# A change to a kernel

A Trainium2 kernel in raw Bass for eight cores. Each change is traced through the code before it is run; then its result is given, and at the end why.

## The inputs

From the reference program:

~~~python
D_MODEL = 1024
BATCH = 4
SEQ = 8192
DEPTH = 1
CHUNK = 64
MIX_WIDTH = D_MODEL
CONV_WIDTH = D_MODEL // 2
CONV_HEADS = 8
CONV_K = 31
GMLP_WIDTH = D_MODEL // 2
GMLP_HEADS = 8
GMLP_HEAD_DIM = GMLP_WIDTH // GMLP_HEADS
GMLP_CHUNK = 2 * CHUNK
IN_WIDTH = 2 * CONV_WIDTH + 2 * GMLP_WIDTH
D_FF = 2816
FFN_CONV_K = 3
NORM_EPS = 1e-6
LN_EPS = 1e-5
kernel_name = "hybrid_conformer_gmlp_convffn_block"
def setup_inputs(seed: int = 0) -> dict:
    key = jax.random.key(seed)
    ks = jax.random.split(key, 24)
    f32 = jnp.float32
    nrm = lambda k, s, scale: jax.random.normal(k, s, f32) * scale
    L = DEPTH
    return {
        "x": jax.random.normal(ks[0], (BATCH, SEQ, D_MODEL), f32),
        "mix_norm_g": 1.0 + nrm(ks[1], (L, D_MODEL), 0.02),
        "w_in": nrm(ks[2], (L, D_MODEL, IN_WIDTH), D_MODEL ** -0.5),
        "b_in": nrm(ks[3], (L, IN_WIDTH), 0.02),
        "conv_a_w": nrm(ks[4], (L, CONV_K, CONV_WIDTH), CONV_K ** -0.5),
        "conv_a_b": nrm(ks[5], (L, CONV_WIDTH), 0.02),
        "ln_a_g": 1.0 + nrm(ks[6], (L, CONV_WIDTH), 0.02),
        "ln_a_b": nrm(ks[7], (L, CONV_WIDTH), 0.02),
        "ln_b_g": 1.0 + nrm(ks[8], (L, GMLP_WIDTH), 0.02),
        "ln_b_b": nrm(ks[9], (L, GMLP_WIDTH), 0.02),
        "w_spatial": nrm(ks[10], (L, GMLP_HEADS, GMLP_CHUNK, GMLP_CHUNK), GMLP_CHUNK ** -0.5),
        "b_spatial": 1.0 + nrm(ks[11], (L, GMLP_HEADS, GMLP_CHUNK), 0.02),
        "w_out": nrm(ks[12], (L, MIX_WIDTH, D_MODEL), MIX_WIDTH ** -0.5),
        "ffn_norm_g": 1.0 + nrm(ks[13], (L, D_MODEL), 0.02),
        "w_up": nrm(ks[14], (L, D_MODEL, 2 * D_FF), D_MODEL ** -0.5),
        "conv_f_w": nrm(ks[15], (L, FFN_CONV_K, 2 * D_FF), FFN_CONV_K ** -0.5),
        "conv_f_b": nrm(ks[16], (L, 2 * D_FF), 0.02),
        "w_down": nrm(ks[17], (L, D_FF, D_MODEL), D_FF ** -0.5),
        "final_norm_g": 1.0 + nrm(ks[18], (D_MODEL,), 0.02),
    }
~~~

## The kernel

This version passes the check below. Parts that the changes do not touch are left out, as marked.

~~~python
import numpy as np
from contextlib import ExitStack
import concourse.bass as bass
import concourse.mybir as mybir
from concourse.bass_utils import run_bass_kernel_spmd
F32 = mybir.dt.float32
BF16 = mybir.dt.bfloat16
AF = mybir.ActivationFunctionType
ALU = mybir.AluOpType
NCORES = 8
D = 1024
SEQ = 8192
TOK = 4096
HALO = 128
TT = 512
# ... lines 16 to 18 left out
KD = D // 128
RMS_EPS = 1e-6
LN_EPS = 1e-5
NSLOT = 4
NSET = 3
NX = 3
SLOT_EL = 4608
CONV_K = 31
NPH = 4
NSH = 9
MB = TT // NPH
# ... lines 30 to 37 left out
C_CFB = C_CFW + 132
C_HM = C_CFB + 44
C_EPSR = C_HM + 1
C_EPSL = C_EPSR + 1
NV = C_EPSL + 1
U_OUT, U_UP, U_DN, U_CV, NUNIT = 4, 6, 17, 25, 29
def unit_el(u):
    return 4096 if u < U_DN else 11 * 256 if u < U_CV else 4 * NSH * 128
def unit_of(item):
    s = item[0]
    if s in ("G", "V"):
        return item[2] // 2
    if s == "B":
        return 2
    if s == "U":
        return 3
    if s == "O":
        return U_OUT + item[2] // 4
    if s == "up":
        return U_UP + item[2] // 2
    if s == "dn":
        return U_DN + 2 * item[2] + item[3]
    if s == "C":
        return U_CV + item[2]
    return None
# ... lines 63 to 100 stand in the diff
    for f in range(1, nt + 1):
        m, t = f + 1, f + 2
        mix = m <= nt
        p += [("cor", f)] if f > 1 else []
        for j in range(NFC):
# ... lines 106 to 108 left out
            if f > 1:
# ... lines 110 to 115 left out
                elif j == 7 and t <= nt:
                    p += [("x", t)]
            if mix:
                p += {
                    0: [("G", m, 0), ("G", m, 1), ("sig", m, 0), ("sig", m, 1)],
                    1: [("V", m, 0), ("glu", m, 0)],
# ... lines 122 to 151 stand in the diff
                p += [("O", m, k), ("xa", m, k)]
                p += [("y1", t, (k,))] if t <= nt else []
            p += [("sq2", m)]
        p += [("dn", f, 2, 0)]
        if mix:
            p += [("st2", m), ("r2", m), ("y2", m)]
        p += [("dn", f, 2, 1), ("xd", f, 2), ("sq3", f, range(6)), ("dn", f, 3, 0), ("dn", f, 3, 1), ("xd", f, 3)]
    p += [("sq3", nt, (6, 7)), ("st3", nt), ("r3", nt)] + [("fin", nt, k) for k in range(KD)]
    return p
def unit_uses(plan):
    uses = []
    for it in plan:
        u = unit_of(it)
        if u is not None and (u, max(it[1], 1)) not in uses:
# ... lines 166 to 169 left out
    for it in plan:
        if it[0] == "up" and n == 8:
            i, n = 0, 4
        if it[0] in ("st1", "st2", "st3", "rs", "G", "V", "B", "U", "S", "C", "O", "ME", "bh"):
# ... lines 174 to 181 left out
def n_cv(m, c):
    return (2 * c + m if m < 2 else 4 * m + c) + 1
def n_o(m, k):
    return (8 * (k // 4) + 4 * m + k % 4 if m < 2 else 8 * m + k) + 1
def n_pair(f, j):
    return (f - 1) * NFC + j
# ... lines 188 to 194 stand in the diff
    vecs_d = dt("vecs", [128, NV], F32, kind="ExternalInput").ap()
    bv_d = dt("bv", [128, 512], F32, kind="ExternalInput").ap()
    wsT_d = dt("wsT", [128, 8, 128], F32, kind="ExternalInput").ap()
    mask_d = dt("maskT", [128, 128], F32, kind="ExternalInput").ap()
# ... lines 199 to 217 stand in the diff
        ring = [sb(f"ring{i}", [128, SLOT_EL], BF16) for i in range(NSLOT)]
        xbuf = [sb(f"xb{i}", [128, KD, TT], F32) for i in range(NX)]
        y = sb("y", [128, KD, TT], BF16)
# ... lines 221 to 227 stand in the diff
        vt = sb("vt", [128, 4, 512], F32)
        vb = sb("vb", [128, 4, 512], BF16)
        st_r = sb("st_r", [128, TT], F32)
        st_mu = sb("st_mu", [128, TT], F32)
        st_t = sb("st_t", [128, TT], F32)
        st_ra = sb("st_ra", [128, TT], F32)
        g = sb("g", [128, NFC, TT], BF16)
        acc = [sb(f"acc{i}", [128, 2, TT], F32) for i in range(NSET)]
# ... lines 236 to 240 left out
        bsb = sb("bsb", [128, 4, 128], F32)
        bv = sb("bv_s", [128, 512], F32)
        vecs = sb("vecs_s", [128, NV], F32)
        onesm = sb("onesm", [128, 128], BF16)
        ones5 = sb("ones5", [128, 128], BF16)
        half = sb("half", [128, 4], F32)
        bst = sb("bst", [128, 4, 6], F32)
# ... lines 248 to 254 stand in the diff
        cvh, cuh = (t[:].rearrange("x q c -> x c q") for t in (cvh_t, cuh_t))
        ych = sb("ych", [128, KD, 4], BF16)
        mxh = sb("mxh", [128, KD, 4], BF16)
        bagh = sb("bagh", [128, 1, 2], F32)
        rsbh = sb("rsbh", [128, 1], F32)
        ps = es.enter_context(nc.psum_tensor("ps", [128, 8, 512], F32))
        y1h = g[:, 0:2, :].rearrange("p a (b t) -> p (a b) t", t=128)
        vbh = g[:, 2:3, :]
        caw = acc[0][:].rearrange("p a t -> p (a t)")[:, 0:16 * NSH * NPH].rearrange("p (g d q) -> p g d q", g=16, d=NSH)
        wsT = acc[1][:].rearrange("p a (b t) -> p (a b) t", t=128)
        maskT = acc[2][:, 0, 0:128]
        same = acc[2][:, 0, 128:160]
        vth = acc[2][:, 1:2, :]
# ... lines 268 to 278 stand in the diff
        pe_up, pe_bh, pe_dh, pe_dn = sem("pe_up"), sem("pe_bh"), sem("pe_dh"), sem("pe_dn")
        a_q1, a_q2, a_q3 = sem("a_q1"), sem("a_q2"), sem("a_q3")
        a_r1, a_r2, a_r3 = sem("a_r1"), sem("a_r2"), sem("a_r3")
        a_th, a_gu, a_gv, a_yc, a_ra, a_mx = (sem("a_th"), sem("a_gu"), sem("a_gv"), sem("a_yc"), sem("a_ra"),
                                              sem("a_mx"))
        a_uv, a_uh, a_si, a_own = sem("a_uv"), sem("a_uh"), sem("a_si"), sem("a_own")
        d_on, d_bsb, d_y1, d_yh, d_y2, d_fin = (sem("d_on"), sem("d_bsb"), sem("d_y1"), sem("d_yh"), sem("d_y2"),
                                                sem("d_fin"))
        d_a, d_vt, d_bag, d_vl, d_mb = sem("d_a"), sem("d_vt"), sem("d_bag"), sem("d_vl"), sem("d_mb")
        d_cw, d_cc, d_hc, d_var, d_ln, d_xa = (sem("d_cw"), sem("d_cc"), sem("d_hc"), sem("d_var"), sem("d_ln"),
                                               sem("d_xa"))
        d_cg, d_cv, d_xd, d_own = sem("d_cg"), sem("d_cv"), sem("d_xd"), sem("d_own")
        p_ms, p_rs, p_add, p_g = sem("p_ms"), sem("p_rs"), sem("p_add"), sem("p_g")
        block = es.enter_context(nc.Block())
        vcol = lambda c: vecs[:, c:c + 1]
        slotv = lambda sl: ring[sl][:, 0:4096].rearrange("p (k e) -> p k e", k=KD)
        width1 = lambda m: HALO if m == 0 else TT
        acols = lambda m: slice(HALO - 32, HALO) if m == 0 else slice(0, TT)
        ocols = lambda m: slice(HALO - 4, HALO) if m == 0 else slice(0, TT)
# ... lines 298 to 304 stand in the diff
        cv_of = lambda m: cvh if m == 0 else vt
        cu_of = lambda m: cuh if m == 0 else cu
        yc_of = lambda m: ych if m == 0 else y1
        mx_of = lambda m: mxh if m == 0 else mx
        x_of = lambda m: xbuf[m % NX]
        ffn_bank = lambda n: 2 * (n % 2)
        ffn_no = lambda f, i: 26 * (f - 1) + i
        def unit_done(u, m):
            if u < 2:
                return pe_v, n_a(m, 2 * u + 1)
            if u == 2:
                return pe_b, n_v(m, 3)
            if u == 3:
                return pe_u, 4 * m + 4
            if u < U_UP:
                return pe_o, n_o(m, 4 * (u - U_OUT) + 3)
            if u < U_DN:
                j = 2 * (u - U_UP) + 1
                return (pe_bh, j + 1) if m == 1 else (pe_up, 2 * n_pair(m, j) + 2)
            if u < U_CV:
                s, h = divmod(u - U_DN, 2)
                return (pe_dh, 4 * (m - 1) + s + 1) if h == 0 else (pe_dn, 8 * (m - 1) + 2 * s + 2)
            return pe_c, n_cv(m, u - U_CV)
        def pe(e):
            started = set()
            held = {}
            def weights(it):
                key = (unit_of(it), max(it[1], 1))
# ... lines 333 to 342 stand in the diff
            def bank(b, sem_read, value):
                if b in held:
                    e.wait_ge(*held[b])
                held[b] = (sem_read, value)
                return ps[:, b, :]
            for it in plan:
                s, m = it[0], it[1]
                b0 = bank_no.get(it + (0,))
                if s in ("st1", "st2", "st3"):
                    ready, rd, done, n, W, src = {
# ... lines 353 to 361 left out
                    i.then_inc(done, 1)
# ... lines 363 to 370 left out
                elif s in ("G", "V", "U"):
# ... lines 372 to 374 left out
                    cols = ocols(m) if s == "U" else acols(m)
                    W = cols.stop - cols.start
                    rd, done = {"G": (a_th, pe_g), "V": (d_a, pe_v), "U": (a_gu, pe_u)}[s]
# ... lines 378 to 383 left out
                    i.then_inc(done, 1)
# ... lines 385 to 392 left out
                elif s == "S":
                    c = it[2]
                    e.wait_ge(d_vl, m + 1)
                    o = bank(b0, d_mb, 4 * m + c + 1)
                    t0 = 124 if m == 0 else 0
                    for b in range(1 if m == 0 else 4):
                        for hh in range(2):
                            h = 2 * c + hh
                            i = e.matmul(o[64 * hh:64 * hh + 64, b * 128:(b + 1) * 128 - t0],
                                         vb_of(m)[:, b, 64 * h:64 * h + 64], wsm[:, h, t0:], start=True, stop=True)
                    i.then_inc(pe_s, 1)
                elif s == "C":
# ... lines 405 to 411 stand in the diff
                            w = ring[sl][:, (q * NSH + d) * 128:(q * NSH + d + 1) * 128]
                            if m == 0:
                                out, col = o[:, q:q + 1], aph[:, 4 * ch + q, d - 1:d]
                            else:
                                out, col = o[:, q * MB:(q + 1) * MB], aph[:, 4 * ch + q, d:d + MB]
                            i = e.matmul(out, w, col, start=d == (1 if m == 0 else 0), stop=d == NSH - 1)
                    i.then_inc(pe_c, 1)
                elif s == "ME":
                    e.wait_ge(a_yc, 2 * m + 2)
                    for part in range(2):
                        o = bank(bank_no[it + (part,)], d_var, m + 1)
                        for c in range(4):
                            i = e.matmul(o[:, 0:no(m)], ones5[:], yc_of(m)[:, 4 * part + c, 0:no(m)],
                                         start=c == 0, stop=c == 3)
                    i.then_inc(pe_me, 1)
                elif s == "O":
                    k = it[2]
                    sv = slotv(weights(it))
                    if k == 0:
                        e.wait_ge(d_mb, 4 * m + 4)
# ... lines 432 to 479 left out
        def act(e):
            own = [0]
            def rsqrt(out, in_, eps, ready):
                own[0] += 1
                e.activation(out=out, in_=in_, func=AF.Ln, bias=vcol(eps), scale=1.0).then_inc(a_own, 1)
# ... lines 485 to 490 left out
            for it in plan:
                s, m = it[0], it[1]
                if s == "sq1":
# ... lines 494 to 497 left out
                    for k in range(KD):
                        if k % 4 == 0:
                            e.wait_ge(xl[m % NX][k // 4], 16 * (m // NX + 1))
                        i = e.activation(out=sq[:, k, 0:width1(m)], in_=x_of(m)[:, k, 0:width1(m)], func=AF.Square)
                    i.then_inc(a_q1, 1)
                elif s == "r1":
                    if m == 0:
                        e.wait_ge(cst, 16)
# ... lines 506 to 509 left out
                    else:
                        e.wait_ge(d_fin, 8 * (m - 3))
                    e.wait_ge(pe_r1, m + 1)
                    rsqrt(st_r[:, 0:width1(m)], ps[:, bank_no[("st1", m, 0)], 0:width1(m)], C_EPSR, a_r1)
                elif s == "sig":
# ... lines 515 to 518 left out
                    e.activation(out=th[c % 2][:, 0:na(m)], in_=ps[:, bank_no[("G", m, c, 0)], 0:na(m)],
                                 func=AF.Sigmoid, bias=vcol(C_BIN + 4 + c), scale=1.0).then_inc(a_th, 1)
                elif s == "gel":
# ... lines 522 to 525 left out
                    for c in it[3]:
                        e.wait_ge(pe_u, 4 * m + c + 1)
                        if m > 1 and c == 0:
                            e.wait_ge(a_mx, 4 * m)
                        e.activation(out=gu_of(m)[:, c, :], in_=ps[:, bank_no[("U", m, c, 0)], 0:no(m)],
                                     func=AF.Gelu, bias=vcol(C_BIN + 8 + c), scale=1.0).then_inc(a_gu, 1)
# ... lines 532 to 540 stand in the diff
                    for c in range(4) if m == 0 else (2 * h, 2 * h + 1):
                        src = cu_of(m)[:, c, :]
                        e.activation(out=yc_of(m)[:, c, :], in_=src, func=AF.Identity, bias=vcol(C_CB + c), scale=1.0)
                        i = e.activation(out=yc_of(m)[:, 4 + c, :], in_=src, func=AF.Square, bias=vcol(C_CB + c),
                                         scale=1.0)
                    i.then_inc(a_yc, 2 if m == 0 else 1)
# ... lines 547 to 549 left out
                elif s == "sil":
                    for c in range(4):
                        e.wait_ge(d_ln, 4 * m + c + 1)
# ... lines 553 to 560 stand in the diff
                    if m == 0:
                        e.wait_ge(pe_r1, min(nt, 2) + 1)
                    elif m == 1 or m == nt:
# ... lines 564 to 566 left out
                    for k in range(KD):
                        e.wait_ge(d_xa, n_o(m, k))
                        i = e.activation(out=sq[:, k, 0:no(m)], in_=x_of(m)[:, k, ocols(m)], func=AF.Square)
                    i.then_inc(a_q2, 1)
                elif s == "r2":
                    if m == 0:
                        e.wait_ge(d_y1, 8 * min(nt, 2) + 8)
# ... lines 574 to 577 left out
                    elif m > 2:
                        e.wait_ge(d_fin, 8 * (m - 2))
# ... lines 580 to 583 left out
                elif s == "up":
# ... lines 585 to 593 left out
                    e.activation(out=bbuf[q % 2][:], in_=ps[:, bb, :], func=AF.Identity, bias=0.0,
                                 scale=vcol(C_CFW + 44 + j)).then_inc(a_uv, 1)
                    e.wait_ge(pe_up, 2 * q + 2)
                    e.activation(out=acg[:, 1, :], in_=ps[:, bb + 1, :], func=AF.Identity,
                                 bias=vcol(C_CFB + NFC + j), scale=vcol(C_CFW + 88 + NFC + j)).then_inc(a_uv, 1)
# ... lines 599 to 615 left out
                elif s == "r3":
                    if m < nt:
                        e.wait_ge(d_y2, 8 * (m + 1))
                    elif nt > 1:
                        e.wait_ge(d_fin, 8 * (nt - 1))
                    e.wait_ge(pe_r3, m)
                    rsqrt(st_r[:], ps[:, bank_no[("st3", m, 0)], :], C_EPSR, a_r3)
        def dve(e):
# ... lines 624 to 643 left out
            for it in plan:
                s, m = it[0], it[1]
                if s == "y1":
# ... lines 647 to 649 left out
                    for k in it[2]:
                        e.scalar_tensor_tensor(out=y1_of(m)[:, k, :], in0=x_of(m)[:, k, 0:width1(m)],
                                               scalar=vcol(C_G1 + k), in1=st_r[:, 0:width1(m)],
                                               op0=ALU.mult, op1=ALU.mult).then_inc(d_y1, 1)
                elif s == "rs":
# ... lines 655 to 661 left out
                    mine(e.tensor_scalar(out=st_mu[:, 0:128], in0=ps[:, bank_no[("rs", c, 0)], 0:128], scalar1=512.0,
                                         scalar2=vcol(C_LBB + c), op0=ALU.mult, op1=ALU.mult))
                    own_done()
                    e.tensor_tensor(out=bsb[:, c, :], in0=bsb[:, c, :], in1=st_mu[:, 0:128],
                                    op=ALU.add).then_inc(d_bsb, 1)
                    e.wait_ge(d_bsb, c + 1)
                elif s == "glu":
                    c = it[2]
# ... lines 670 to 693 stand in the diff
                                    op=ALU.add).then_inc(d_vt, 1)
                elif s == "bn":
                    b = it[2]
# ... lines 697 to 701 left out
                elif s == "vln":
                    e.wait_ge(p_rs, m + 1)
                    bg, rs = (bagh, rsbh) if m == 0 else (bag, rsb)
# ... lines 705 to 710 left out
                elif s == "mb":
# ... lines 712 to 719 left out
                    else:
                        blk = lambda t: t.rearrange("p (b t) -> p b t", t=128)
                        mine(e.scalar_tensor_tensor(out=blk(tmp), in0=blk(pp), scalar=vcol(C_LBG + c),
                                                    in1=bsb[:, c:c + 1, :].to_broadcast([128, 4, 128]),
                                                    op0=ALU.mult, op1=ALU.add))
                    own_done()
                    e.tensor_tensor(out=mx_of(m)[:, 4 + c, :], in0=tmp, in1=gu_of(m)[:, c, :],
                                    op=ALU.mult).then_inc(d_mb, 1)
                elif s == "cw":
                    ch = it[1]
                    n = use_no[(U_CV + ch, 1)]
# ... lines 731 to 737 stand in the diff
                            out=w, in0=caw[:, 4 * ch + q, :, :].unsqueeze(3).to_broadcast([128, NSH, NPH, 32]),
                            in1=same.unsqueeze(1).unsqueeze(1).to_broadcast([128, NSH, NPH, 32]), op=ALU.mult)
                    i.then_inc(d_cw, 1)
                elif s == "cev":
                    ch = it[2]
                    e.wait_ge(pe_c, n_cv(m, ch))
                    if ch == 0:
                        e.wait_ge(d_vl, m + 1)
# ... lines 746 to 753 stand in the diff
                    mine(e.tensor_copy(out=st_mu[:, 0:W], in_=ps[:, bank_no[("ME", m, 0)], 0:W]))
                    own_done()
                    mine(e.tensor_tensor(out=st_t[:, 0:W], in0=st_mu[:, 0:W], in1=st_mu[:, 0:W], op=ALU.mult))
                    own_done()
                    e.tensor_tensor(out=st_t[:, 0:W], in0=ps[:, bank_no[("ME", m, 1)], 0:W], in1=st_t[:, 0:W],
                                    op=ALU.subtract).then_inc(d_var, 1)
# ... lines 760 to 769 stand in the diff
                    e.wait_ge(a_ra, m + 1)
                    for c in range(4):
                        e.wait_ge(d_own, own[0] - 3 + c)
                        e.tensor_tensor(out=cu_of(m)[:, c, :], in0=cu_of(m)[:, c, :], in1=st_ra[:, 0:W],
                                        op=ALU.mult).then_inc(d_ln, 1)
# ... lines 775 to 780 left out
                elif s == "y2":
                    e.wait_ge(a_r2, m + 1)
                    if m == 0:
# ... lines 784 to 788 left out
                        e.tensor_scalar(out=yh[:], in0=yh[:], scalar1=vcol(C_HM), scalar2=None,
                                        op0=ALU.mult).then_inc(d_yh, 1)
                    else:
                        for k in range(KD):
                            e.scalar_tensor_tensor(out=y[:, k, :], in0=x_of(m)[:, k, :], scalar=vcol(C_G2 + k),
                                                   in1=st_r[:], op0=ALU.mult, op1=ALU.mult).then_inc(d_y2, 1)
# ... lines 795 to 797 left out
                elif s == "up":
# ... lines 799 to 818 left out
                    e.scalar_tensor_tensor(out=acg[:, 1, 1:TT], in0=ps[:, bb + 1, 0:TT - 1], scalar=tap(1, 1),
                                           in1=acg[:, 1, 1:TT], op0=ALU.mult, op1=ALU.add).then_inc(d_cv, 1)
# ... lines 821 to 828 left out
                elif s == "fin":
                    k = it[2]
                    e.wait_ge(a_r3, m)
                    xk = x_of(m)[:, k, :]
                    e.scalar_tensor_tensor(out=xk, in0=xk, scalar=vcol(C_G3 + k), in1=st_r[:],
                                           op0=ALU.mult, op1=ALU.mult).then_inc(d_fin, 1)
        def pool(e):
            def gate(q, j):
                acg = acc[q % NSET]
# ... lines 838 to 851 stand in the diff
                    e.wait_ge(d_bag, n_v(m, nb - 1))
                    if m == 0:
                        e.wait_ge(p_ms, 1)
                    var = bg[:, :, 1]
                    e.tensor_scalar(out=var, in0=var, scalar1=LN_EPS, scalar2=1.0, op0=ALU.add,
                                    op1=ALU.mult).then_inc(p_ms, 1)
                    e.wait_ge(p_ms, m + 2)
                    e.tensor_tensor(out=rs[:], in0=var, in1=half[:, 0:nb], op=ALU.pow).then_inc(p_rs, 1)
                elif s == "up":
# ... lines 861 to 864 left out
                    e.tensor_tensor(out=ag[:, 1:TT], in0=ag[:, 1:TT], in1=bbuf[q % 2][:, 0:TT - 1],
                                    op=ALU.add).then_inc(p_add, 1)
                    if j > 0:
                        gate(q - 1, j - 1)
# ... lines 869 to 956 stand in the diff
        block.gpsimd(pool)
        block.sync(sp)
    return nc
def _host_inputs(x, mix_norm_g, w_in, b_in, conv_a_w, conv_a_b, ln_a_g, ln_a_b, ln_b_g, ln_b_b,
                 w_spatial, b_spatial, w_out, ffn_norm_g, w_up, conv_f_w, conv_f_b, w_down, final_norm_g):
    f = lambda v: np.asarray(v, dtype=np.float32)
    x = f(x)
    col = lambda v, n: f(v).reshape(n, 128).T
    vecs = np.zeros((128, NV), np.float32)
# ... lines 966 to 981 left out
    caw = np.zeros((NPH, 32, 16, NSH, NPH), np.float32)
# ... lines 983 to 989 left out
    def unit(mat, starts):
        cols = np.concatenate([np.arange(s, s + 128) for s in starts])
# ... lines 992 to 997 left out
    common = {
        "wio": wio, "wup": wup, "wdn": wdn,
        "bv": np.ascontiguousarray(np.broadcast_to(f(b_in[0])[None, 1536:2048], (128, 512))),
        "wsT": np.ascontiguousarray(f(w_spatial[0]).transpose(2, 0, 1)),
        "maskT": np.triu(np.ones((128, 128), np.float32)),
        "bs": np.ascontiguousarray(np.repeat(f(b_spatial[0]), 64, axis=0).reshape(4, 128, 128).transpose(1, 0, 2)),
        "caw": np.ascontiguousarray(caw.reshape(128, 16, NSH, NPH)),
        "same": np.tile(np.eye(32, dtype=np.float32), (NPH, 1)),
    }
    in_maps = []
# ... lines 1008 to 1021 stand in the diff
def kernel(**inputs):
    in_maps = _host_inputs(**inputs)
    nc = build_nc()
    res = run_bass_kernel_spmd(nc, in_maps, core_ids=list(range(NCORES)))
# ... lines 1026 to 1030 stand in the diff
~~~

## The check

Each version is built for the chip and then run in the instruction-level simulator with its race detector on. The run must end, and the outputs must be finite and agree with the reference within bounds. A version can fail by a data race, a semaphore race, a deadlock, NaN or inf, wrong values, a read of memory that it has not written, or a refusal by the build. The simulator fills memory that was never written with NaN and refuses most reads of bytes that still belong to an earlier tile.

## Change 1, to the kernel above

~~~diff
--- before.py
+++ after.py
@@ -63,38 +63,38 @@
 def make_plan(nt):
     p = []
     both = (0, 1)
-    p += [("sq1", 0), ("st1", 0), ("r1", 0), ("y1", 0, range(8)), ("sq1", 1), ("st1", 1), ("r1", 1), ("y1", 1, range(8))]
+    p += [("sq1", 0), ("st1", 0), ("r1", 0), ("y1", 0, range(8))]
+    p += [("rs", c) for c in range(4)]
+    p += [("sq1", 1), ("st1", 1), ("r1", 1), ("y1", 1, range(8))]
     for c in (0, 2):
         for m in both:
             p += [("G", m, c), ("G", m, c + 1), ("sig", m, c), ("sig", m, c + 1)]
             p += [("V", m, c), ("V", m, c + 1), ("glu", m, c), ("glu", m, c + 1)]
-        p += [("keep", c // 2)]
-    p += [("rs", c) for c in range(4)]
-    p += [("ain", 0), ("ain", 1)]
+    p += [("ainw", 1), ("cw", 0), ("cw", 1)]
     p += [("B", 0, 0), ("vb", 0, 0), ("B", 1, 0), ("vb", 1, 0), ("B", 1, 1), ("vb", 1, 1), ("B", 1, 2), ("vb", 1, 2),
-          ("B", 1, 3), ("vb", 1, 3), ("keep", 2)]
-    p += [("U", 0, c) for c in range(4)] + [("U", 1, c) for c in range(4)] + [("keep", 3)]
+          ("B", 1, 3), ("vb", 1, 3)]
+    p += [("ainr", 1)]
+    p += [("U", 0, c) for c in range(4)] + [("U", 1, c) for c in range(4)]
     p += [("gel", 0, (0,), range(4)), ("gel", 1, range(4), range(4))]
-    p += [("cw", 0), ("cw", 1)]
-    p += [("bn", 0, 0), ("rstd", 0), ("bn", 1, 0), ("bn", 1, 1), ("bn", 1, 2), ("bn", 1, 3), ("rstd", 1)]
-    p += [("vln", 0), ("vln", 1), ("cw", 2), ("cw", 3)]
+    p += [("cw", 2), ("bn", 0, 0), ("rstd", 0), ("bn", 1, 0), ("bn", 1, 1), ("bn", 1, 2), ("bn", 1, 3), ("rstd", 1)]
+    p += [("cw", 3), ("vln", 0), ("vln", 1)]
     p += [("C", 0, 0), ("C", 1, 0), ("cev", 0, 0), ("cev", 1, 0), ("C", 0, 1), ("C", 1, 1), ("cev", 0, 1), ("cev", 1, 1)]
+    p += [("bkw", 1, 0)]
+    p += [("C", 0, 2), ("C", 1, 2), ("cev", 0, 2), ("cev", 1, 2), ("C", 0, 3), ("C", 1, 3), ("cev", 0, 3), ("cev", 1, 3)]
     p += [("S", m, c) for m in both for c in range(4)] + [("mb", m, c) for m in both for c in range(4)]
-    p += [("back", 1, 0)]
-    p += [("C", 0, 2), ("C", 1, 2), ("cev", 0, 2), ("cev", 1, 2), ("C", 0, 3), ("C", 1, 3), ("cev", 0, 3), ("cev", 1, 3)]
-    p += [("back", 0, 0), ("back", 1, 1)]
+    p += [("bkw", 1, 1), ("bkr", 1, 0), ("bkw", 0, 0), ("bkr", 1, 1), ("bkr", 0, 0)]
     if nt >= 2:
-        p += [("x", 2), ("sq1", 2)]
-    p += [("ylc", 0, 0), ("ME", 0), ("ylc", 1, 0), ("ylc", 1, 1), ("ME", 1)]
-    if nt >= 2:
-        p += [("st1", 2), ("r1", 2)]
+        p += [("x", 2)]
+    p += [("ylc", 1, 0), ("ylc", 1, 1), ("ylc", 0, 0), ("ME", 0), ("ME", 1)]
     p += [("lna", 0), ("ra", 0), ("lnb", 0), ("sil", 0), ("lna", 1), ("ra", 1), ("lnb", 1), ("sil", 1)]
     if nt >= 2:
-        p += [("y1", 2, range(8)), ("hcp", 2)]
+        p += [("sq1", 2)]
     for u in (0, 4):
         for m in both:
             for k in range(u, u + 4):
                 p += [("O", m, k), ("xa", m, k)]
+    if nt >= 2:
+        p += [("st1", 2), ("r1", 2), ("y1", 2, range(8)), ("hcp", 2)]
     p += [("sq2", 0), ("st2", 0), ("r2", 0), ("y2", 0), ("sq2", 1), ("st2", 1), ("r2", 1), ("y2", 1)]
     if nt >= 3:
         p += [("x", 3)]
@@ -122,30 +122,30 @@
                     2: [("V", m, 1), ("glu", m, 1)],
                     3: [("G", m, 2), ("G", m, 3), ("sig", m, 2), ("sig", m, 3)],
                     4: [("V", m, 2), ("glu", m, 2)],
-                    5: [("V", m, 3), ("glu", m, 3), ("ain", m)],
-                    6: [("B", m, 0), ("vb", m, 0)],
+                    5: [("V", m, 3), ("glu", m, 3)],
+                    6: [("B", m, 0), ("vb", m, 0), ("ainw", m)],
                     7: [("B", m, 1), ("vb", m, 1)],
-                    8: [("U", m, 0), ("U", m, 1), ("gel", m, (0, 1), (0, 1))],
+                    8: [("ainr", m), ("U", m, 0), ("U", m, 1), ("gel", m, (0, 1), (0, 1))],
                     9: [("B", m, 2), ("vb", m, 2), ("bn", m, 0), ("bn", m, 1)],
                     10: [("B", m, 3), ("vb", m, 3)],
                     11: [("U", m, 2), ("U", m, 3), ("gel", m, (2, 3), (2, 3))],
-                    12: [("bn", m, 2), ("bn", m, 3), ("rstd", m)],
-                    13: [("vln", m), ("C", m, 0), ("cev", m, 0)],
+                    12: [("bn", m, 2), ("bn", m, 3), ("rstd", m), ("C", m, 0)],
+                    13: [("vln", m), ("cev", m, 0), ("C", m, 1), ("cev", m, 1)],
                     14: [("S", m, 0), ("S", m, 1), ("mb", m, 0), ("mb", m, 1)],
-                    15: [("C", m, 1), ("cev", m, 1)],
-                    16: [("S", m, 2), ("S", m, 3), ("mb", m, 2), ("mb", m, 3), ("back", m, 0)],
-                    17: [("C", m, 2), ("cev", m, 2)],
-                    18: [("C", m, 3), ("cev", m, 3), ("back", m, 1)],
-                    20: [("ylc", m, 0)],
-                    21: [("ylc", m, 1)],
+                    15: [("bkw", m, 0), ("C", m, 2), ("cev", m, 2)],
+                    16: [("S", m, 2), ("S", m, 3), ("mb", m, 2), ("mb", m, 3), ("bkr", m, 0)],
+                    17: [("C", m, 3), ("cev", m, 3)],
+                    18: [("bkw", m, 1), ("ylc", m, 0)],
+                    19: [("bkr", m, 1)],
+                    20: [("ylc", m, 1)],
                 }.get(j, [])
         p += [("sq1", t)] if t <= nt else []
-        p += [("dn", f, 0, 0), ("dn", f, 0, 1), ("xd", f, 0)]
+        p += [("dn", f, 0, 0), ("dn", f, 1, 0), ("dn", f, 0, 1), ("xd", f, 0)]
         if mix:
             p += [("ME", m)]
             p += [("st1", t), ("r1", t)] if t <= nt else []
             p += [("lna", m), ("ra", m), ("lnb", m), ("sil", m)]
-        p += [("dn", f, 1, 0), ("dn", f, 1, 1), ("xd", f, 1)]
+        p += [("dn", f, 1, 1), ("xd", f, 1)]
         if mix:
             p += [("hcp", t)] if t <= nt else []
             for k in range(KD):
@@ -188,7 +188,8 @@
 def build_nc(nt=NT):
     nc = bass.Bass("TRN2", target_bir_lowering=False)
     dt = nc.dram_tensor
-    xT = dt("xT", [D, HALO + nt * TT], F32, kind="ExternalInput").ap()
+    x0_d = dt("x0", [128, KD, HALO], F32, kind="ExternalInput").ap()
+    xt_d = dt("xt", [nt, 128, KD, TT], F32, kind="ExternalInput").ap()
     wio_d = dt("wio", [U_UP, 128, 4096], F32, kind="ExternalInput").ap()
     wup_d = dt("wup", [U_DN - U_UP, 128, 4096], F32, kind="ExternalInput").ap()
     wdn_d = dt("wdn", [U_CV - U_DN, 128, 2816], F32, kind="ExternalInput").ap()
@@ -199,19 +200,28 @@
     bs_d = dt("bs", [128, 4, 128], F32, kind="ExternalInput").ap()
     caw_d = dt("caw", [128, 16, NSH, NPH], F32, kind="ExternalInput").ap()
     same_d = dt("same", [128, 32], F32, kind="ExternalInput").ap()
-    outT = dt("outT", [D, nt * TT], F32, kind="ExternalOutput").ap()
+    out_d = dt("out", [nt, 128, KD, TT], F32, kind="ExternalOutput").ap()
     kept_d = [dt(f"kept{u}", [128, unit_el(u)], BF16, kind="Internal").ap() for u in range(NUNIT)]
-    xT_v = xT.rearrange("(k p) t -> p k t", p=128)
-    outT_v = outT.rearrange("(k p) t -> p k t", p=128)
+    abn_d = dt("abn", [NPH, 32, 16, 8 + MB], BF16, kind="Internal").ap()
+    cbn_d = dt("cbn", [2, NPH, 128, 2, MB], F32, kind="Internal").ap()
+    cbh_d = dt("cbh", [128, NPH, 4], F32, kind="Internal").ap()
     plan = make_plan(nt)
     uses = unit_uses(plan)
     use_no = {key: n for n, key in enumerate(uses)}
     bank_no = psum_banks(plan)
-    wl_val, loaded = {}, [0] * NSLOT
+    cast_val, keep_val, load_val = {}, {}, {}
+    casts, keeps, loads = [0] * NSLOT, [0] * NSLOT, [0] * NSLOT
     for n, (u, m) in enumerate(uses):
-        if m > 1 or U_OUT <= u < U_CV:
-            loaded[n % NSLOT] += 16
-            wl_val[n] = loaded[n % NSLOT]
+        sl = n % NSLOT
+        if m > 1:
+            loads[sl] += 16
+            load_val[n] = loads[sl]
+        else:
+            keeps[sl] += 16
+            keep_val[n] = keeps[sl]
+            if u < U_CV:
+                casts[sl] += 16
+                cast_val[n] = casts[sl]
     with ExitStack() as es:
         sem = lambda name: es.enter_context(nc.semaphore(name))
         sb = lambda name, shape, dtp: es.enter_context(nc.sbuf_tensor(name, shape, dtp))
@@ -221,7 +231,7 @@
         y1 = sb("y1", [128, KD, TT], BF16)
         mx = sb("mx", [128, KD, TT], BF16)
         sq = sb("sq", [128, KD, TT], BF16)
-        a = sb("a", [128, 4, NPH, MB], BF16)
+        a = sb("a", [128, 4, NPH, 8 + MB], BF16)
         aph = sb("aph", [128, 16, 8 + MB], BF16)
         th = [sb(f"th{i}", [128, TT], F32) for i in range(2)]
         cu = sb("cu", [128, 4, TT], F32)
@@ -248,7 +258,6 @@
         bag = sb("bag", [128, 4, 2], F32)
         rsb = sb("rsb", [128, 4], F32)
         yh = sb("yh", [128, KD, 2], BF16)
-        ah = sb("ah", [128, 4, NPH, 8], BF16)
         guh = sb("guh", [128, 4, 4], F32)
         cvh_t = sb("cvh", [128, 4, 4], F32)
         cuh_t = sb("cuh", [128, 4, 4], F32)
@@ -268,11 +277,12 @@
         cst, cst2 = sem("cst"), sem("cst2")
         xl = [[sem(f"xl{i}{h}") for h in range(2)] for i in range(NX)]
         wl = [sem(f"wl{i}") for i in range(NSLOT)]
-        wc = [sem(f"wc{i}") for i in range(4)]
-        wk = [sem(f"wk{i}") for i in range(8)]
-        wd = {u: sem(f"wd{u}") for u in range(U_OUT, U_CV)}
-        s_ain, s_ainh, s_bk, s_bkh = sem("s_ain"), sem("s_ainh"), [sem("s_bk0"), sem("s_bk1")], sem("s_bkh")
-        ost = [sem(f"ost{k}") for k in range(KD)]
+        wc = [sem(f"wc{i}") for i in range(NSLOT)]
+        wk = [sem(f"wk{i}") for i in range(NSLOT)]
+        s_ainw, s_ain = sem("s_ainw"), sem("s_ain")
+        s_bkw, s_bk = [sem("s_bkw0"), sem("s_bkw1")], [sem("s_bk0"), sem("s_bk1")]
+        s_bkhw, s_bkh = sem("s_bkhw"), sem("s_bkh")
+        ost = [sem(f"ost{i}") for i in range(4)]
         pe_r1, pe_r2, pe_r3, pe_rs = sem("pe_r1"), sem("pe_r2"), sem("pe_r3"), sem("pe_rs")
         pe_g, pe_v, pe_b, pe_u, pe_s = sem("pe_g"), sem("pe_v"), sem("pe_b"), sem("pe_u"), sem("pe_s")
         pe_c, pe_me, pe_o = sem("pe_c"), sem("pe_me"), sem("pe_o")
@@ -298,7 +308,7 @@
         na = lambda m: 32 if m == 0 else TT
         no = lambda m: 4 if m == 0 else TT
         y1_of = lambda m: y1h if m == 0 else y1
-        a_of = lambda m: ah if m == 0 else a
+        a_of = lambda m: a[:, :, :, 0:8] if m == 0 else a[:, :, :, 8:8 + MB]
         vt_of = lambda m: vth if m == 0 else vt
         vb_of = lambda m: vbh if m == 0 else vb
         gu_of = lambda m: guh if m == 0 else cu
@@ -333,10 +343,10 @@
                 n = use_no[key]
                 if key not in started:
                     started.add(key)
-                    if n in wl_val:
-                        e.wait_ge(wl[n % NSLOT], wl_val[n])
-                    elif key[0] < U_OUT:
-                        e.wait_ge(wc[key[0]], 16)
+                    if n in load_val:
+                        e.wait_ge(wl[n % NSLOT], load_val[n])
+                    elif n in cast_val:
+                        e.wait_ge(wc[n % NSLOT], cast_val[n])
                     else:
                         e.wait_ge(d_cw, key[0] - U_CV + 1)
                 return n % NSLOT
@@ -405,7 +415,7 @@
                     ch = it[2]
                     sl = weights(it)
                     if ch == 0:
-                        e.wait_ge(*((s_ainh, 256) if m == 0 else (s_ain, 256 * m)))
+                        e.wait_ge(s_ain, 16 * max(m, 1))
                     o = bank(b0, d_cc, n_cv(m, ch))
                     for q in range(4):
                         for d in range(1 if m == 0 else 0, NSH):
@@ -532,9 +542,9 @@
                 elif s == "ylc":
                     h = it[2]
                     if m == 0:
-                        e.wait_ge(s_bkh, 256)
+                        e.wait_ge(s_bkh, 16)
                     else:
-                        e.wait_ge(s_bk[h], 256 * m)
+                        e.wait_ge(s_bk[h], 16 * m)
                     if h == 0:
                         e.wait_ge(pe_u, 4 * m + 4)
                         e.wait_ge(pe_b, n_v(m, 0 if m == 0 else 3))
@@ -553,8 +563,8 @@
                         if m == 0:
                             out, in_ = mxh[:, c, :], cuh[:, c, :]
                         else:
-                            out = mx[:, c, :].rearrange("p (m q) -> p q m", q=NPH)
-                            in_ = cu[:, c, :].rearrange("p (q m) -> p q m", q=NPH)
+                            out = mx[:, c, :].rearrange("p (m q) -> p m q", q=NPH)
+                            in_ = cu[:, c, :].rearrange("p (q m) -> p m q", q=NPH)
                         e.activation(out=out, in_=in_, func=AF.Silu, bias=vcol(C_LAB + c),
                                      scale=vcol(C_LAG + c)).then_inc(a_mx, 1)
                 elif s == "sq2":
@@ -670,24 +680,23 @@
                     e.wait_ge(pe_v, n_a(m, c))
                     e.wait_ge(a_th, n_a(m, c))
                     if m >= 2:
-                        e.wait_ge(s_ain, 256 * (m - 1))
-                    pm = lambda t: t.rearrange("x (m p) -> x m p", p=NPH)
-                    i = e.scalar_tensor_tensor(out=a_of(m)[:, c, :, :].rearrange("x p m -> x m p"),
-                                               in0=pm(ps[:, bank_no[("V", m, c, 0)], 0:na(m)]),
+                        e.wait_ge(d_hc, m - 1)
+                    pm = lambda t: t.rearrange("x (m p) -> x p m", p=NPH)
+                    ac = a_of(m)[:, c, :, :]
+                    i = e.scalar_tensor_tensor(out=ac, in0=pm(ps[:, bank_no[("V", m, c, 0)], 0:na(m)]),
                                                scalar=vcol(C_BIN + c), in1=pm(th[c % 2][:, 0:na(m)]),
                                                op0=ALU.add, op1=ALU.mult)
                     if m == 0:
                         mine(i)
                         own_done()
-                        i = e.tensor_scalar(out=ah[:, c, :, :], in0=ah[:, c, :, :], scalar1=vcol(C_HM), scalar2=None,
-                                            op0=ALU.mult)
+                        i = e.tensor_scalar(out=ac, in0=ac, scalar1=vcol(C_HM), scalar2=None, op0=ALU.mult)
                     i.then_inc(d_a, 1)
                 elif s == "vb":
                     b = it[2]
                     e.wait_ge(pe_b, n_v(m, b))
                     if m >= 2 and b == 0:
-                        e.wait_ge(s_bk[0], 256 * (m - 1))
-                        e.wait_ge(s_bk[1], 256 * (m - 1))
+                        e.wait_ge(s_bkw[0], 64 * (m - 1))
+                        e.wait_ge(s_bkw[1], 64 * (m - 1))
                     if m == 0:
                         e.wait_ge(cst2, 96)
                     e.tensor_tensor(out=vt_of(m)[:, b, :], in0=ps[:, bank_no[("B", m, b, 0)], :], in1=bv[:],
@@ -731,7 +740,7 @@
                     sl = n % NSLOT
                     e.wait_ge(cst2, 96)
                     e.wait_ge(*unit_done(*uses[n - NSLOT]))
-                    e.wait_ge(wk[uses[n - NSLOT][0]], 16)
+                    e.wait_ge(wk[sl], keep_val[n - NSLOT])
                     for q in range(4):
                         w = ring[sl][:, q * NSH * 128:(q + 1) * NSH * 128].rearrange("x (d p c) -> x d p c", d=NSH, p=NPH)
                         i = e.tensor_tensor(
@@ -746,8 +755,8 @@
                     e.tensor_copy(out=cv_of(m)[:, ch, :],
                                   in_=ps[:, bank_no[("C", m, ch, 0)], 0:no(m)]).then_inc(d_cc, 1)
                 elif s == "hcp":
-                    e.wait_ge(pe_c, 4 * m)
-                    e.tensor_copy(out=aph[:, :, 0:8], in_=aph[:, :, MB:MB + 8]).then_inc(d_hc, 1)
+                    e.wait_ge(s_ainw, 64 * (m - 1))
+                    e.tensor_copy(out=a[:, :, :, 0:8], in_=a[:, :, :, MB:MB + 8]).then_inc(d_hc, 1)
                 elif s == "lna":
                     W = no(m)
                     e.wait_ge(pe_me, m + 1)
@@ -760,10 +769,10 @@
                 elif s == "lnb":
                     W = no(m)
                     if m == 0:
-                        e.wait_ge(s_bkh, 256)
+                        e.wait_ge(s_bkh, 16)
                     else:
                         for h in range(2):
-                            e.wait_ge(s_bk[h], 256 * m)
+                            e.wait_ge(s_bk[h], 16 * m)
                     for c in range(4):
                         mine(e.scalar_tensor_tensor(out=cu_of(m)[:, c, :], in0=cu_of(m)[:, c, :], scalar=vcol(C_CB + c),
                                                     in1=st_mu[:, 0:W], op0=ALU.add, op1=ALU.subtract))
@@ -838,14 +847,27 @@
                 e.wait_ge(a_si, q + 1)
                 e.wait_ge(d_cv, q + 1)
                 e.tensor_tensor(out=g[:, j, :], in0=acg[:, 0, :], in1=acg[:, 1, :], op=ALU.mult).then_inc(p_g, 1)
-            for u in range(U_OUT):
-                e.dma_start(out=ring[u][:, 0:4096], in_=wio_d[u]).then_inc(wc[u], 16)
+            cast = [0]
+            def casts(upto):
+                while cast[0] < min(upto + 1, len(uses)):
+                    n = cast[0]
+                    cast[0] += 1
+                    if n not in cast_val:
+                        continue
+                    u, sl = uses[n][0], n % NSLOT
+                    if n >= NSLOT:
+                        e.wait_ge(*unit_done(*uses[n - NSLOT]))
+                        if n - NSLOT in keep_val:
+                            e.wait_ge(wk[sl], keep_val[n - NSLOT])
+                    src = wio_d[u] if u < U_UP else wup_d[u - U_UP] if u < U_DN else wdn_d[u - U_DN]
+                    e.dma_start(out=ring[sl][:, 0:unit_el(u)], in_=src).then_inc(wc[sl], 16)
+            casts(NSLOT - 1)
             e.memset(half[:], -0.5).then_inc(p_ms, 1)
-            for u in range(U_OUT, U_CV):
-                src = wio_d[u] if u < U_UP else wup_d[u - U_UP] if u < U_DN else wdn_d[u - U_DN]
-                e.dma_start(out=kept_d[u], in_=src).then_inc(wd[u], 16)
             for it in plan:
                 s, m = it[0], it[1]
+                u = unit_of(it)
+                if u is not None:
+                    casts(use_no[(u, max(m, 1))] + NSLOT - 1)
                 if s == "rstd":
                     nb = 1 if m == 0 else 4
                     bg, rs = (bagh, rsbh) if m == 0 else (bag, rsb)
@@ -869,88 +891,103 @@
                     if j == NFC - 1:
                         gate(q, j)
         def sp(e):
-            moved = [4]
-            def moves(upto):
-                while moved[0] < min(upto + 1, len(uses)):
-                    n = moved[0]
-                    moved[0] += 1
-                    if n not in wl_val:
+            nk, nl = [0], [0]
+            def keep(upto):
+                while nk[0] < min(upto + 1, len(uses)):
+                    n = nk[0]
+                    nk[0] += 1
+                    if n not in keep_val:
                         continue
                     u, sl = uses[n][0], n % NSLOT
-                    if U_OUT <= u < U_CV:
-                        if uses[n][1] == 1:
-                            e.wait_ge(wd[u], 16)
+                    if n in cast_val:
+                        e.wait_ge(wc[sl], cast_val[n])
                     else:
-                        if uses[n][1] == 2:
-                            e.wait_ge(wk[u if u < U_OUT else 4 + u - U_CV], 16)
-                    pu, pm = uses[n - NSLOT]
-                    e.wait_ge(*unit_done(pu, pm))
-                    if pm == 1 and pu >= U_CV:
-                        e.wait_ge(wk[4 + pu - U_CV], 16)
+                        e.wait_ge(d_cw, u - U_CV + 1)
+                    e.dma_start(out=kept_d[u], in_=ring[sl][:, 0:unit_el(u)]).then_inc(wk[sl], 16)
+            def load(upto):
+                while nl[0] < min(upto + 1, len(uses)):
+                    n = nl[0]
+                    nl[0] += 1
+                    if n not in load_val:
+                        continue
+                    (u, m), sl = uses[n], n % NSLOT
+                    if m == 2:
+                        first = use_no[(u, 1)]
+                        e.wait_ge(wk[first % NSLOT], keep_val[first])
+                    e.wait_ge(*unit_done(*uses[n - NSLOT]))
+                    if n - NSLOT in keep_val:
+                        e.wait_ge(wk[sl], keep_val[n - NSLOT])
                     e.dma_start(out=ring[sl][:, 0:unit_el(u)], in_=kept_d[u]).then_inc(wl[sl], 16)
             def load_x(m):
-                c0, W = (0, HALO) if m == 0 else (HALO + (m - 1) * TT, TT)
+                W = HALO if m == 0 else TT
+                src = x0_d if m == 0 else xt_d[m - 1]
                 for h in range(2):
                     if m == 3:
                         e.wait_ge(d_yh, 1)
                     elif m > 3:
-                        for k in range(4 * h, 4 * h + 4):
-                            e.wait_ge(ost[k], 16 * (m - 3))
+                        for i in (2 * h, 2 * h + 1):
+                            e.wait_ge(ost[i], 16 * (m - 3))
                     e.dma_start(out=x_of(m)[:, 4 * h:4 * h + 4, 0:W],
-                                in_=xT_v[:, 4 * h:4 * h + 4, c0:c0 + W]).then_inc(xl[m % NX][h], 16)
-            e.dma_start(out=vecs[:], in_=vecs_d).then_inc(cst, 16)
+                                in_=src[:, 4 * h:4 * h + 4, :]).then_inc(xl[m % NX][h], 16)
             load_x(0)
             load_x(1)
-            for o, i in ((bv[:], bv_d), (wsT, wsT_d), (maskT, mask_d), (bsb[:], bs_d), (caw, caw_d), (same, same_d)):
+            e.dma_start(out=vecs[:], in_=vecs_d).then_inc(cst, 16)
+            for o, i in ((caw, caw_d), (same, same_d), (wsT, wsT_d), (maskT, mask_d), (bsb[:], bs_d), (bv[:], bv_d)):
                 e.dma_start(out=o, in_=i).then_inc(cst2, 16)
-            seen = 0
             for it in plan:
                 s, m = it[0], it[1]
                 u = unit_of(it)
-                if u is not None and use_no[(u, max(m, 1))] >= seen:
-                    moves(seen + NSLOT - 1)
-                    seen += 1
-                if s == "keep":
-                    e.wait_ge(wc[m], 16)
-                    e.dma_start(out=kept_d[m], in_=ring[m][:, 0:4096]).then_inc(wk[m], 16)
-                elif s == "cw":
-                    e.wait_ge(d_cw, m + 1)
-                    e.dma_start(out=kept_d[U_CV + m], in_=ring[use_no[(U_CV + m, 1)] % NSLOT][:]).then_inc(wk[4 + m], 16)
-                elif s == "x":
+                if u is not None:
+                    n = use_no[(u, max(m, 1))]
+                    keep(n + 1)
+                    load(n + NSLOT - 1)
+                if s == "x":
                     load_x(m)
-                elif s == "ain":
+                elif s == "ainw":
                     e.wait_ge(d_a, n_a(m, 3))
                     if m >= 2:
-                        e.wait_ge(d_hc, m - 1)
-                    cols = slice(0, 8) if m == 0 else slice(8, 8 + MB)
+                        e.wait_ge(s_ain, 16 * (m - 1))
+                    for q in range(4):
+                        e.dma_start(out=abn_d.rearrange("p c (h q) m -> q c h p m", q=4)[q],
+                                    in_=a[32 * q:32 * q + 32, :, :, :]).then_inc(s_ainw, 16)
+                elif s == "ainr":
+                    e.wait_ge(s_ainw, 64 * m)
+                    if m >= 2:
+                        e.wait_ge(pe_c, 4 * m)
+                    e.dma_start(out=aph[:], in_=abn_d.rearrange("p c g m -> (p c) g m")).then_inc(s_ain, 16)
+                elif s == "bkw":
+                    h = it[2]
+                    if m == 0:
+                        e.wait_ge(d_cc, n_cv(0, 3))
+                        for p in range(NPH):
+                            e.dma_start(out=cbh_d.rearrange("(q c) p h -> p c q h", q=4)[p],
+                                        in_=cvh_t[32 * p:32 * p + 32, :, :]).then_inc(s_bkhw, 16)
+                        continue
+                    e.wait_ge(d_cc, n_cv(m, 2 * h + 1))
+                    if m >= 2:
+                        e.wait_ge(s_bk[h], 16 * (m - 1))
                     for p in range(NPH):
-                        for q in range(4):
-                            e.dma_start(out=aph[32 * p:32 * p + 32, q::4, cols],
-                                        in_=a_of(m)[32 * q:32 * q + 32, :, p, :]).then_inc(s_ainh if m == 0 else s_ain, 16)
-                elif s == "back":
+                        e.dma_start(out=cbn_d[h, p].rearrange("(q c) h m -> c h q m", q=4),
+                                    in_=vt[32 * p:32 * p + 32, 2 * h:2 * h + 2, :].rearrange(
+                                        "c h (q m) -> c h q m", q=4)).then_inc(s_bkw[h], 16)
+                elif s == "bkr":
                     h = it[2]
                     if m == 0:
-                        e.wait_ge(d_cc, n_cv(0, 3))
-                        done = s_bkh
-                    else:
-                        chs, done = slice(2 * h, 2 * h + 2), s_bk[h]
-                        e.wait_ge(d_cc, n_cv(m, 2 * h + 1))
-                        e.wait_ge(d_mb, 4 * m + 2 * h + 2)
-                    split = lambda t: t.rearrange("x c (a m) -> x c a m", a=4)
-                    for p in range(NPH):
-                        for q in range(4):
-                            if m == 0:
-                                out, in_ = cuh_t[32 * q:32 * q + 32, p, :], cvh_t[32 * p:32 * p + 32, q, :]
-                            else:
-                                out = split(cu[32 * q:32 * q + 32, chs, :])[:, :, p, :]
-                                in_ = split(vt[32 * p:32 * p + 32, chs, :])[:, :, q, :]
-                            e.dma_start(out=out, in_=in_).then_inc(done, 16)
+                        e.wait_ge(s_bkhw, 64)
+                        e.dma_start(out=cuh_t[:], in_=cbh_d).then_inc(s_bkh, 16)
+                        continue
+                    e.wait_ge(s_bkw[h], 64 * m)
+                    e.wait_ge(d_mb, 4 * m + 2 * h + 2)
+                    e.dma_start(out=cu[:, 2 * h:2 * h + 2, :].rearrange("x h (p m) -> x h p m", p=NPH),
+                                in_=cbn_d[h].rearrange("p x h m -> x h p m")).then_inc(s_bk[h], 16)
                 elif s == "fin":
                     k = it[2]
-                    e.wait_ge(d_fin, 8 * (m - 1) + k + 1)
-                    e.dma_start(out=outT_v[:, k, (m - 1) * TT:m * TT], in_=x_of(m)[:, k, :]).then_inc(ost[k], 16)
-            for k in range(KD):
-                e.wait_ge(ost[k], 16 * nt)
+                    if k % 2:
+                        e.wait_ge(d_fin, 8 * (m - 1) + k + 1)
+                        e.dma_start(out=out_d[m - 1][:, k - 1:k + 1, :],
+                                    in_=x_of(m)[:, k - 1:k + 1, :]).then_inc(ost[k // 2], 16)
+            for i in range(4):
+                e.wait_ge(ost[i], 16 * nt)
         block.tensor(pe)
         block.scalar(act)
         block.vector(dve)
@@ -1008,14 +1045,15 @@
     for c in range(NCORES):
         b, half = divmod(c, 2)
         t0 = half * TOK
-        xt = np.zeros((D, HALO + TOK), np.float32)
-        xt[:, HALO:] = x[b, t0:t0 + TOK, :].T
+        rows = lambda t: t.T.reshape(KD, 128, -1).transpose(1, 0, 2)
+        x0 = np.zeros((128, KD, HALO), np.float32)
         v = vecs.copy()
         if half:
-            xt[:, :HALO] = x[b, t0 - HALO:t0, :].T
+            x0[:] = rows(x[b, t0 - HALO:t0, :])
             v[:, C_HM] = 1.0
         m = dict(common)
-        m["xT"] = xt
+        m["x0"] = x0
+        m["xt"] = np.stack([rows(x[b, t:t + TT, :]) for t in range(t0, t0 + TOK, TT)])
         m["vecs"] = v
         in_maps.append(m)
     return in_maps
@@ -1026,5 +1064,5 @@
     out = np.empty((4, SEQ, D), np.float32)
     for c in range(NCORES):
         b, half = divmod(c, 2)
-        out[b, half * TOK:(half + 1) * TOK, :] = res.results[c]["outT"].T
+        out[b, half * TOK:(half + 1) * TOK, :] = res.results[c]["out"].transpose(0, 3, 2, 1).reshape(TOK, D)
     return out
~~~

### Trace

1. Hunks in order.
 - Plan prologue: `rs` moves up. `ain`/`back` split into `ainw`/`ainr` and `bkw`/`bkr`. `keep` items vanish. `cw`, `ylc`, `sq1 2` and `st1 2` move.
 - Plan body: mix items shift between `j` values, and `dn f 1 0` moves before `dn f 0 1`.
 - DRAM: `xT`/`outT` become `x0`, `xt`, `out`; bounces `abn`, `cbn`, `cbh` are added. `wl_val` becomes `cast_val`, `keep_val`, `load_val`.
 - SBUF: `a` gains 8 halo columns per phase; `ah` goes.
 - Semaphores: `wc`, `wk` become per slot; `wd` goes; `s_ainw`, `s_bkw`, `s_bkhw` arrive; `ost` shrinks to 4.
 - PE: weight waits and the `C` wait. ACT: `ylc` waits, `sil` views. DVE: `glu`, `vb`, `cw`, `hcp`, `lnb`.
 - Pool: weight casts into the ring. SP: rewritten. Host: layouts.

2. Halo and phase layout of `a`. For m=0, `a[:, :, :, 0:8]` takes 32 columns as 4 phases of 8; for m>=1 the tile takes columns 8 to 135. `ainw` writes `abn[p, c, 4h+q, m]` from `a[32q+c, h, p, m]`, and `ainr` reads it as partition 32p+c, group 4h+q. That is what the old `aph[32 * p:32 * p + 32, q::4, cols]` received. `ainw 1` waits for `d_a` at `n_a(1,3)`. Every m=0 `glu` precedes the last m=1 `glu` on the vector queue, and the m=0 mask writes carry `d_a`, so the halo is included.

3. Can a later `glu` overwrite `a` while a DMA reads it? `hcp 2` waits `s_ainw >= 64`, all four writes of tile 1. It copies columns 128:136 to 0:8 and raises `d_hc` to 1. `glu` with m=2 waits `d_hc >= 1`. Tile 3 uses 128 and 2. The bounce is protected by `s_ain >= 16*(m-1)` before rewriting, and `aph` by `pe_c >= 4*m`: 8 for m=2, where `n_cv(1,3)` = 8; 12 for m=3, where `n_cv(2,3)` = 12. Closed.

4. The way back. `bkw` places `vt[32p+c, 2h+hh, q, m]` in `cbn[h, p][32q+c, hh, m]`, and `bkr` reads that into `cu[32q+c, 2h+hh, p, m]`, the old mapping. Four increments of 16 give 64 per round, and `e.wait_ge(s_bkw[h], 64 * m)` asks for all of them. For m=0, `cvh_t[32p+c, q, ch]` reaches `cuh_t[32q+c, p, ch]`. The next round waits for `s_bk[h]` before rewriting `cbn`. `vb` of tile 2 waits 64 on both `s_bkw`. The mapping and the counts close.

5. Ring slots in the prologue. Uses 0 to 3 are units 0 to 3, uses 4 to 7 the conv units, 8 and 9 the output units. SP keeps uses 0 and 1 at the first `G`, use 2 at unit 1, use 3 at `B`. `cw 0` needs use 0 finished and `wk[0] >= 16`, both available. At `U`, `keep(4)` waits `d_cw >= 1`; `cw 0` and `cw 1` stand before `vb` on the vector queue and need nothing from that SP point. Use 8 is cast when Pool reaches `C 0 1`, after `pe_c >= 2` and `wk[0] >= 32`; SP issues that keep at use 4. No cycle.

6. Ring slots in the body, f=1. Assuming the unseen `up` item opens each `j`, use 16 is `B` of tile 2, 17 is the `up` unit of j=8, 19 that of j=10. Pool at use 17 casts 20 and waits for `B(2,3)` at j=10. Is use 19 already present, as PE passes `up 10` first? It was cast at use 16, behind `up 7`. Pool has by then issued gate 6, so accumulator sets through q=9 are free. PE reaches `B(2,3)`, as far as the printed lines show. SP at use 19 waits for `U(2,3)` at j=11, whose weights (use 18) were loaded at use 15. No cycle appears; some `up` lines are left out.

7. `dn f 1 0` before `dn f 0 1`. `pe_dh` still rises in the order s=0, s=1, and `pe_dn` likewise. `ffn_no(f, 22+s)` would alternate bank pairs, so two open sums would use different banks; the `dn` code itself is left out.

8. The reordered `ylc` items. Old order: `("ylc", 0, 0), ("ME", 0), ("ylc", 1, 0), ("ylc", 1, 1), ("ME", 1)`. New order: `("ylc", 1, 0), ("ylc", 1, 1), ("ylc", 0, 0), ("ME", 0), ("ME", 1)`. The increment is unchanged: `i.then_inc(a_yc, 2 if m == 0 else 1)`. The consumer is unchanged too: `e.wait_ge(a_yc, 2 * m + 2)`.
 Values by hand, old: `ylc 0` gives 2 and `ME 0` waits 2; the two halves of tile 1 give 4 and `ME 1` waits 4.
 New: `ylc 1 0` gives 1, `ylc 1 1` gives 2, and only then does `ylc 0 0` give 4.

9. Does anything else hold `ME 0` until `ych` is written? `ME 0` waits for `a_yc >= 2` and for its banks, through `bank(..., d_var, m + 1)`. The bank wait concerns earlier PSUM readers. Preceding PE items are the `S` and `C` matmuls, none of which waits on `ylc 0`. So the semaphore reaches 2 on the last instruction of `ylc 1 1`, and PE may start `e.matmul(o[:, 0:no(m)], ones5[:], yc_of(m)[...])` with `yc_of(0)` = `ych`. ScalarE writes `ych` only afterwards, in `ylc 0 0`, which additionally waits `s_bkh >= 16`. The Trainium skill's architecture page says engines run in parallel and synchronize only through semaphores, so plan order gives no protection.

10. What is in `ych` then? It has its own allocation, and in the printed lines its only writer is `ylc 0 0`. The eight small activations and the eight matmuls overlap or the matmuls run first. PE's read and ScalarE's write of the same bytes have no ordering edge on any schedule. `ME 1` waits for 4, reached only after `ylc 0 0`, so it is sound. All increments come from ScalarE's own queue, so the semaphore itself is not raced; its threshold names the wrong producer.

11. Remaining places. `sil` permutes both views alike. `fin` stores chunk pairs after the odd chunk's `d_fin`, and `load_x` for m>3 waits the two `ost` semaphores covering its half. The host's `rows` and the final transpose match `[nt, 128, KD, TT]`. `sq2 0` waits `pe_r1 >= 3`, so the later `st1 2` has read `sq` first.

12. Weighing. The missing edge between `ylc 0 0` and `ME 0` is certain by the counts; bounces, halo copy and ring traffic close. The expected report is an unordered write and read of `ych`. The same fault could instead surface as a read of never-written bytes, or as the NaN they hold, if the simulator objects at the read. The forecast is a data race.

Verdict before the run: it fails with a data race (chance of passing: 4 in 100).

### Result

The version read memory that it had not written, or went out of bounds.

~~~text
RuntimeError: Attempt to read data for sbuf tensor ych (id: 52) accessed memory that's uninitialized
~~~

## Trying a fix

Steps 8 to 10 found this: the two halves of tile 1 raise `a_yc` to 2, so `ME 0` reads `ych`, the tensor named in the message, before `ylc 0 0` writes it. `ME 0` has to wait for 4; this keeps the new order of the `ylc` items.

~~~diff
--- before.py
+++ after.py
@@ -428,5 +428,5 @@
                     i.then_inc(pe_c, 1)
                 elif s == "ME":
-                    e.wait_ge(a_yc, 2 * m + 2)
+                    e.wait_ge(a_yc, max(2 * m + 2, 4))
                     for part in range(2):
                         o = bank(bank_no[it + (part,)], d_var, m + 1)
~~~

`ylc 0 0` is the third item and lifts `a_yc` from 2 to 4, so a wait for 4 covers `ych`; later tiles still wait for 6, 8 and so on. None of the three `ylc` items waits for an `ME`, so no cycle arises. The risk is a fault that the early stop hid: the moved `st1 2`, the `dn` order, the ring traffic or the stores, partly in left-out lines. Passing is somewhat more likely than not. Chance of passing: 72 in 100.

The patched version passed the check.

The run confirms that the threshold was the fault and that no second one stopped the check; the patched version was not run on a chip. The patch cures the fault and gives up nothing: `ylc 0 0` stands last of the three `ylc` items on ScalarE's queue, so a wait that covers it takes in both halves of tile 1 anyway. `ME 1` and the later tiles keep their thresholds. The printed lines show no other place to mend.

## Why change 1 failed

The rule that decides the case is in the code: a count proves only the increments that must have happened to reach it. Before the change `ylc 0 0` stood first, so any count of 2 included its increment, and the threshold `2 * m + 2` rested on that order.

A chip would be exposed too: engines synchronize only through semaphores, by the Trainium skill's architecture page, so the mean and variance sums for tile 0 could use stale bytes.

The trace in hindsight. Steps 8 to 10 found the right wait, and their counts hold. The forecast went wrong in step 12: "The expected report is an unordered write and read of `ych`." It assumed that the race would be reported before the read was checked for written bytes. Step 10 had already noted that `ych` "has its own allocation" and a single printed writer, and step 9 that this writer comes later on ScalarE and waits for `s_bkh` besides. With the check's rule against reading unwritten memory, a first read ahead of the only write points to that refusal. Step 10's "overlap or the matmuls run first" left this open when the queue order favoured the early read, and step 12 named the outcome only as an alternative.

One detail of step 5 is off: "SP issues that keep at use 4". By `keep(n + 1)` SP issues the keep of use 4 one use earlier, at `U`, as the same step says before; nothing turns on it. No second fault was named. The closures of steps 6 and 7 rest partly on lines left out; the patched version passed the simulator, which agrees with them there.

To carry over. When producers that raise one semaphore are reordered, recount which of them reach each waiter's threshold; if the buffer left uncovered has no earlier writer and the read can run before its first write, a read of unwritten memory is a likelier report from this check than a race.
